# A change to a kernel

A Trainium2 kernel in raw Bass. Each change is traced through the code before it is run; then its result is given, and at the end why.

## The inputs

From the reference program:

~~~python
D_MODEL = 1024
BATCH = 1
SEQ = 1024
DEPTH = 2
DEC_BATCH = 8
DEC_SEQ = 8
PAST_LEN = 8192
PAGE_SIZE = 128
N_MIXERS = 2
N_ATT_LAYERS = (DEPTH + 1) // 2
N_DN_LAYERS = DEPTH // 2
EPS = 1e-6
N_HEADS = 8
HEAD_DIM = D_MODEL // N_HEADS
N_KV_HEADS = 2
GROUP = N_HEADS // N_KV_HEADS
ATT_WIDTH = N_HEADS * HEAD_DIM
IDX_HEADS = 8
IDX_DIM = 64
TOPK_MAX = 256
Q_BLOCK = 128
ATT_SIZES = (ATT_WIDTH, N_KV_HEADS * HEAD_DIM, N_KV_HEADS * HEAD_DIM, IDX_HEADS * IDX_DIM, IDX_DIM, IDX_HEADS, ATT_WIDTH)
ATT_IN = 2 * ATT_WIDTH + 2 * N_KV_HEADS * HEAD_DIM + IDX_HEADS * IDX_DIM + IDX_DIM + IDX_HEADS
DN_HEADS = 8
DN_DK = 128
DN_DV = 128
DN_WIDTH = DN_HEADS * DN_DV
CONV_W = 4
CONV_DIM = 2 * DN_HEADS * DN_DK + DN_WIDTH
CHUNK = 64
DN_IN = CONV_DIM + DN_WIDTH + 2 * DN_HEADS
kernel_name = 'dsa_gated_deltanet_hybrid_step'
_drawn_inputs = setup_inputs
def setup_inputs(seed: int = 0) -> dict:
    key = jax.random.key(seed)
    ks = jax.random.split(key, 24)
    n_pages = PAST_LEN // PAGE_SIZE
    n_pool = (5 * DEC_BATCH * n_pages) // 4
    def nrm(k, shape, scale=1.0):
        return scale * jax.random.normal(k, shape, jnp.float32)
    page_table = jax.random.permutation(ks[7], n_pool)[: DEC_BATCH * n_pages].reshape(DEC_BATCH, n_pages).astype(jnp.int32)
    dt = jnp.exp(jax.random.uniform(ks[20], (N_DN_LAYERS, DN_HEADS), jnp.float32, np.log(1e-3), np.log(1e-1)))
    return {
        'x_prompt': nrm(ks[0], (BATCH, SEQ, D_MODEL)),
        'x_sample': nrm(ks[1], (DEC_BATCH, DEC_SEQ, D_MODEL)),
        'cache_k': nrm(ks[2], (n_pool, PAGE_SIZE, N_ATT_LAYERS, N_KV_HEADS, HEAD_DIM)),
        'cache_v': nrm(ks[3], (n_pool, PAGE_SIZE, N_ATT_LAYERS, N_KV_HEADS, HEAD_DIM)),
        'cache_idx_k': nrm(ks[4], (n_pool, PAGE_SIZE, N_ATT_LAYERS, IDX_DIM)),
        'state_dn_S': nrm(ks[5], (DEC_BATCH, N_DN_LAYERS, DN_HEADS, DN_DK, DN_DV), 0.1),
        'state_dn_conv': nrm(ks[6], (DEC_BATCH, N_DN_LAYERS, CONV_W - 1, CONV_DIM)),
        'page_table': page_table,
        'att_norm': 1.0 + nrm(ks[8], (N_ATT_LAYERS, D_MODEL), 0.05),
        'att_w_in': nrm(ks[9], (N_ATT_LAYERS, D_MODEL, ATT_IN), D_MODEL ** -0.5),
        'att_q_gain': 1.0 + nrm(ks[10], (N_ATT_LAYERS, HEAD_DIM), 0.05),
        'att_k_gain': 1.0 + nrm(ks[11], (N_ATT_LAYERS, HEAD_DIM), 0.05),
        'att_ik_gain': 1.0 + nrm(ks[12], (N_ATT_LAYERS, IDX_DIM), 0.05),
        'att_w_out': nrm(ks[13], (N_ATT_LAYERS, ATT_WIDTH, D_MODEL), ATT_WIDTH ** -0.5),
        'dn_norm': 1.0 + nrm(ks[14], (N_DN_LAYERS, D_MODEL), 0.05),
        'dn_w_in': nrm(ks[15], (N_DN_LAYERS, D_MODEL, DN_IN), D_MODEL ** -0.5),
        'dn_conv_w': nrm(ks[16], (N_DN_LAYERS, CONV_W, CONV_DIM), CONV_W ** -0.5),
        'dn_A_log': jnp.log(jax.random.uniform(ks[17], (N_DN_LAYERS, DN_HEADS), jnp.float32, 1.0, 16.0)),
        'dn_dt_bias': dt + jnp.log(-jnp.expm1(-dt)),
        'dn_o_gain': 1.0 + nrm(ks[18], (N_DN_LAYERS, DN_DV), 0.05),
        'dn_w_out': nrm(ks[19], (N_DN_LAYERS, DN_WIDTH, D_MODEL), DN_WIDTH ** -0.5),
    }
def setup_inputs(seed=0):
    import zlib
    import numpy as np
    out = dict(_drawn_inputs(seed))
    spreads = {}
    factors = {'att_q_gain': 8.0}
    for name, (base, spread) in spreads.items():
        noise = np.random.default_rng([zlib.crc32(name.encode()), seed]).standard_normal(out[name].shape)
        drawn = base * np.exp(spread * noise) if base else spread * noise
        out[name] = __import__('jax').numpy.asarray(drawn.astype(out[name].dtype))
    for name, factor in factors.items():
        out[name] = (out[name] * factor).astype(out[name].dtype)
    return out
~~~

## The kernel

This version passes the check below. Parts that the changes do not touch are left out, as marked.

~~~python
from contextlib import ExitStack
import numpy as np
import concourse.bass as bass
from concourse import mybir
F32 = mybir.dt.float32
I32 = mybir.dt.int32
U32 = mybir.dt.uint32
ALU = mybir.AluOpType
ACT = mybir.ActivationFunctionType
AX = mybir.AxisListType
P = 128
DM = 1024
KT = DM // P
SEQ = 1024
NT = SEQ // P + 1
ROWS = NT * P
DB, DS = 8, 8
NS = DB * DS
# ... lines 19 to 22 left out
H, G, HD = 8, 2, 128
# ... lines 24 to 27 left out
NB = SEQ // P
FREE = TOPK // P
KM = [P * i * (i + 1) // 2 for i in range(NB + 1)]
CONV = 3072
CW_TAPS = 4
# ... lines 33 to 47 left out
RING = 8
# ... lines 49 to 63 left out
    def link(ins):
        n[0] += 1
        ins.then_inc(sem, 1)
        eng.wait_ge(sem, n[0])
# ... lines 68 to 122 left out
        self.keep, self.group, self.junk, self.sums, self.late, self.limit, self.nxt = keep, group, junk, sums, late, limit, nxt
# ... lines 124 to 164 left out
def index_project(nc, env):
    d, keep = env["dram"], env["keep"]
# ... lines 167 to 169 left out
    with ExitStack() as ctx:
        def sb(name, shape, dt=F32):
            return ctx.enter_context(nc.sbuf_tensor(name, shape, dt))
        def sem(name):
            return new_sem(nc, env, "ix_" + name)
# ... lines 175 to 206 left out
        xg_ok, ssx_ok, rsx_ok, tp_done, tp_evac = (sem(s) for s in ("xg_ok", "ssx_ok", "rsx_ok", "tp_done", "tp_evac"))
# ... lines 208 to 225 left out
        def _(sp):
            wv = d["att_w_in"].rearrange("l (k p) n -> p (l k) n", p=P)
# ... lines 228 to 534 left out
def sample_scores(nc, env):
    d, keep = env["dram"], env["keep"]
# ... lines 537 to 540 left out
    with ExitStack() as ctx:
        def sb(name, shape, dt=F32):
            return ctx.enter_context(nc.sbuf_tensor(name, shape, dt))
        def sem(name):
            return new_sem(nc, env, name)
# ... lines 546 to 575 left out
        def _(sp):
            sp.dma_start(cmn[:], d["c_new_causal"]).then_inc(loads, 16)
            wv = d["att_w_in"].rearrange("l (k p) n -> p (l k) n", p=P)
# ... lines 579 to 581 left out
        def _(pool):
            for n in range(RING, NGI * DB):
                gb, kb = divmod(n - RING, DB)
# ... lines 585 to 673 left out
def head_project(nc, env, between):
    d, keep = env["dram"], env["keep"]
    m, NC, ACC = NT, 5, 6
    QK = (H + G) * HD
    with ExitStack() as ctx:
        def sb(name, shape, dt=F32):
            return ctx.enter_context(nc.sbuf_tensor(name, shape, dt))
        def sem(name):
            return new_sem(nc, env, "hp_" + name)
# ... lines 683 to 694 left out
        rsh = sb("rsh", [P, 2, H + G])
# ... lines 696 to 698 left out
        acc = ctx.enter_context(nc.psum_tensor("acc", [P, ACC, 512], F32))
        ident, xnT, wa, kT, kTn, v_nat, rsx = (keep[k] for k in ("ident", "xnT", "w_kvq", "kT", "kT_new", "v_nat", "rsx"))
        wa_in, wb_in = env["wa_in"], [sem(f"wb_in{c}") for c in range(3)]
        const_in, gains_ok, pool_chain, qsc_ok = sem("const_in"), sem("gains_ok"), sem("pool_chain"), sem("qsc_ok")
        tp_done, tp_evac, mm_done, raw_ok, ssh_ok, rsh_ok, acc_rd, nat_ok = (
            sem(s) for s in ("tp_done", "tp_evac", "mm_done", "raw_ok", "ssh_ok", "rsh_ok", "acc_rd", "nat_ok"))
# ... lines 705 to 750 left out
        def _(sp):
            wv = d["att_w_in"].rearrange("l (k p) n -> p (l k) n", p=P)
# ... lines 753 to 767 left out
            def first_block():
                blk, row = keep["first_blk"], slice(P, 2 * P)
# ... lines 770 to 840 left out
        def _(act):
            wv = d["att_w_in"].rearrange("l (k p) n -> p (l k) n", p=P)
# ... lines 843 to 995 left out
    keep = env["keep"]
# ... lines 997 to 999 left out
        link = state.setdefault("link", chain(dve, sem))
# ... lines 1001 to 1010 left out
def prompt_attend(nc, env, between):
    d, keep = env["dram"], env["keep"]
# ... lines 1013 to 1017 left out
    with ExitStack() as ctx:
        def sb(name, shape, dt=F32):
            return ctx.enter_context(nc.sbuf_tensor(name, shape, dt))
        def sem(name):
            return new_sem(nc, env, name)
# ... lines 1023 to 1025 left out
        rs = sb("rs_blk", [P, H])
# ... lines 1027 to 1034 left out
        x1_in, ss_ok, rs_ok, xn_ok = [env["stores"]["dx_in0"], env["stores"]["dx_in1"]], *(env["stores"][k] for k in ("dss_ok", "drs_ok", "dxn_ok"))
        gx_in = sem("gx_in")
        half_ok = sem("half_pa")
        once = env["stores"]["pa_once"]
# ... lines 1039 to 1043 left out
        tp_done = sem("tpb_done")
# ... lines 1045 to 1106 left out
        def _(pool):
            link = chain(pool, pch)
            link(pool.memset(mhalf[:], -0.5))
            def gated(k):
                i, u = divmod(k, 2)
                hh = slice(4 * u, 4 * u + 4)
                v = og[:, i % 2, 512 * u:512 * (u + 1)]
                if u == 0:
                    pool.wait_ge(g_in[i % 2], 16 * (i // 2 + 1))
                pool.wait_ge(o_taken, 4 * k + 4)
                link(pool.tensor_tensor(v, v, gate[:, i % 2, 512 * u:512 * (u + 1)], ALU.mult))
                pool.wait_ge(ri_ok, k + 1)
                v = v.rearrange("p (h e) -> p h e", e=HD)
                pool.tensor_tensor(v, v, ri[:, hh].unsqueeze(2).broadcast_to([P, 4, HD]), ALU.mult).then_inc(og_ok, 1)
# ... lines 1121 to 1315 left out
def dn_inputs(nc, env, between):
    d, keep = env["dram"], env["keep"]
# ... lines 1318 to 1320 left out
    with ExitStack() as ctx:
        def sb(name, shape, dt=F32):
            return ctx.enter_context(nc.sbuf_tensor(name, shape, dt))
        def sem(name):
            return new_sem(nc, env, name)
# ... lines 1326 to 1330 left out
        go = sb("gain_o", [P, HD])
        th = sb("tanh_z", [P, 2, DM])
        gz = sb("gz", [P, 2, DM])
        ss, rs = keep["dn_ss"], keep["dn_rs"]
        mhalf = sb("mhalf_dn", [P, 1])
        acc_ch, mm_ch = keep["acc_ch"], env["mm_ch"]
        tpb = acc_ch[:].rearrange("p a (b c) -> p a b c", b=4)
        acc = ctx.enter_context(nc.psum_tensor("acc_dn", [P, 6, 512], F32))
        ba, al, dtb, w_ch, cw_n = (keep[k] for k in ("ba", "a_log", "dt_bias", "w_ch", "conv_w_nat"))
        junk = w_ch[:, WR, :, :].rearrange("p k n -> p (k n)")
        once = sem("dn_once")
        wz_in = [env["stores"]["wz_in0"], sem("wz_in1"), sem("wz_in2")]
        x_in = [env["stores"]["dx_in0"], env["stores"]["dx_in1"], sem("dx_in2")]
        y_out = [env["stores"][f"y1_out{u}"] for u in range(2)]
        ss_ok, rs_ok, xn_ok = (env["stores"][k] for k in ("dss_ok", "drs_ok", "dxn_ok"))
        tp_done, tp_evac = sem("dtp_done"), sem("dtp_evac")
        mm_done, th_ok, gz_ok, ba_ok = sem("dmm_done"), sem("dth_ok"), sem("dgz_ok"), sem("dba_ok")
# ... lines 1348 to 1361 left out
        def gated(n):
            return 2 * n + 2 if n < 2 else 4 * (n // 2) + 3 + n % 2
# ... lines 1364 to 1505 left out
        def _(act):
# ... lines 1507 to 1535 left out
            for p in range(1, PAIRS):
# ... lines 1537 to 1552 left out
                act.wait_ge(gz_ok, n - 1)
                act.activation(th[:, 0, 0:512], bank(p, 0), ACT.Silu).then_inc(th_ok, 1)
# ... lines 1555 to 1567 left out
            ins.then_inc(ba_ok, 1)
        @block.vector
        def _(dve):
# ... lines 1571 to 1593 left out
            def norm(n):
                dve.wait_ge(rs_ok, n + 1)
                dve.scalar_tensor_tensor(x[n % XR], x[n % XR], rs[:, n % 2, :], gx, ALU.mult, ALU.mult).then_inc(xn_ok, 1)
# ... lines 1597 to 1611 left out
            def inputs():
                dve.wait_ge(wz_in[0], 16)
                dve.wait_ge(wz_in[1], 16)
# ... lines 1615 to 1624 left out
            def part2(p):
# ... lines 1626 to 1632 left out
                dve.wait_ge(gz_ok, n)
                dve.tensor_tensor(th[:, 1, 512:1024], u2, p5, ALU.add).then_inc(c22_ok, 1)
            def out12(p):
                dve.wait_ge(prod, made(p, 5))
                dve.wait_ge(u1_ok, p)
                dve.tensor_tensor(th[:, 0, 512:1024], u1, bank(p, 2), ALU.add).then_inc(c12_ok, 1)
            def out21(p):
                dve.wait_ge(prod, made(p, 6))
                dve.tensor_tensor(th[:, 1, 0:512], u2, bank(p, 0), ALU.subtract).then_inc(c21_ok, 1)
# ... lines 1642 to 1679 left out
            t1, t2 = keep["w_out_s"][:, half1, :], keep["w_out_s"][:, half2, :]
# ... lines 1681 to 1692 left out
def conv_attend(nc, env, between):
    d, keep = env["dram"], env["keep"]
    ident, xT, kTn, cw, og = (keep[k] for k in ("ident", "xT", "kT_new", "conv_w", "og_s"))
    top_v, top_i = keep["top_v"], keep["top_i"]
    w, cw_n, ba, al, dtb = (keep[k] for k in ("w_ch", "conv_w_nat", "ba", "a_log", "dt_bias"))
    beta, g_dec = keep["beta"][:, 1:, :], keep["g"][:, 1:, :]
    NCH = CONV // P
    YR = 3
# ... lines 1701 to 1728 left out
    with ExitStack() as ctx:
        def sb(name, shape, dt=F32):
            return ctx.enter_context(nc.sbuf_tensor(name, shape, dt))
        def sem(name):
            return new_sem(nc, env, name)
        t1 = sb("t1_g", [P, NB, H])
# ... lines 1735 to 1742 stand in the diff
        sel = keep["sel"]
        key, phys = sel["key"], sel["phys"]
        bias = sb("slot_bias", [NS, TOPK])
        seln = sb("sel_new", [NS, DS])
        selb = sb("sel_bias", [NS, 4, DS])
        hit = keep["scores"][0:NS, 0:DS * TOPK].rearrange("p (s k) -> p s k", k=TOPK)
# ... lines 1749 to 1758 left out
        vg = keep["home"][:, 0:VR * 512].rearrange("p (r c e) -> p r c e", c=2, e=256)
        kg_more = keep["home"][:, VR * 512:].rearrange("p (r c e) -> p r c e", c=2, e=256)
# ... lines 1761 to 1765 left out
        wo = [keep["w_out_s"][:], keep["scores"][:, 0:H * 512].rearrange("p (h n) -> p h n", h=H)]
        ws = keep["home"][:].rearrange("p (a k n) -> p a k n", a=2, k=KT)
        wo_in, ws_in = ([env["stores"][f"{k}{i}"] for i in range(2)] for k in ("wo_s_in", "ws_in"))
        xs_in, ys_done = env["stores"]["xs_in"], env["stores"]["ys_done"]
# ... lines 1770 to 1773 left out
        rs = sb("rs", [P, 1])
        pTn = sb("pT_new", [32, 2, P])
        o_s = sb("o_rows", [P, G * HD])
        acc, mm = keep["acc_ch"], env["mm_ch"]
        acc2 = ctx.enter_context(nc.psum_tensor("acc_ch2", [P, 512], F32))
        bank = (acc[:, 0, :], acc[:, 1, :], acc2[:])
# ... lines 1780 to 1785 left out
        half1, half2 = slice(0, 4), slice(4, 8)
# ... lines 1787 to 1792 left out
        ga, gb, ach = sem("g_act"), sem("g_dve"), sem("g_chain_act")
        cw_t, zero_ok, x_ok, tail_ok, tail_t, nb_ok, conv_ok, silu_ok = (
            sem("ch_" + s) for s in ("cw_t", "zero_ok", "x_ok", "tail_ok", "tail_t", "nb_ok", "conv_ok", "silu_ok"))
        st = [env["stores"][f"qkv_out{u}"] for u in range(YR)]
        nb_out = env["stores"]["nb_out"]
        dch = sem("dve_chain_ch")
        mk_in, row_t, row_ok, mask_done, mask_ok = (sem("sel_" + s) for s in ("mk_in", "row_t", "row_ok", "mask_done", "mask_ok"))
# ... lines 1800 to 1802 left out
        pad_ok, qTq_ok, gT_done, gT_ok, kT_done, kT_ok, dot_done, lg_done, mx_ok, ex_ok, pr_ok, pt_done, pt_ok, v_read, os_ok, ot_done, o_ok = (
            sem("sa_" + s) for s in ("pad_ok", "qTq_ok", "gT_done", "gT_ok", "kT_done", "kT_ok", "dot_done", "lg_done", "mx_ok", "ex_ok", "pr_ok", "pt_done", "pt_ok", "v_read", "os_ok", "ot_done", "o_ok"))
# ... lines 1805 to 1808 left out
        def _(sp):
            wv = d["dn_w_in"].rearrange("l (k p) n -> p (l k) n", p=P)
            def load(c):
                if 4 <= c < 6:
                    sp.wait_ge(mm, 2 * (c - 3))
# ... lines 1814 to 1816 left out
                sp.dma_start(weights(c), wv[:, :, c * P:(c + 1) * P]).then_inc(w_in[c % 4], 16)
            load(3)
            sp.dma_start(keep["dn_gain"][:], d["dn_norm_cols"]).then_inc(env["stores"]["dg_in"], 16)
# ... lines 1820 to 1826 left out
            def store(c):
                sp.wait_ge(silu_ok, c + 1)
                sp.dma_start(d["qkv_d"][c][:, P:], y[:, c % YR, :]).then_inc(st[c % YR], 16)
# ... lines 1830 to 1846 left out
            sp.wait_ge(prod, made(PAIRS - 1, 6))
            sp.dma_start(keep["w_more_s"], wv[:, :, 1024:1536]).then_inc(env["stores"]["ws_in2"], 16)
            store(NCH - 2)
# ... lines 1850 to 1856 stand in the diff
        def _(pool):
            pool.memset(xp[:, :, 0:CW_TAPS - 1], 0.0).then_inc(zero_ok, 1)
            def keys(j):
# ... lines 1860 to 1870 left out
            pool.wait_ge(row_ok, 1)
            for j in range(NS + QT + AHEAD):
# ... lines 1873 to 1876 left out
                if j == 2:
                    pool.memset(qpad[:], 0.0).then_inc(pad_ok, 1)
                if j == 6:
                    pool.memset(ppad[:], 0.0).then_inc(pad_ok, 1)
# ... lines 1881 to 1883 left out
        def _(pe):
# ... lines 1885 to 1895 left out
            def mask(t):
                pe.wait_ge(mask_ok, t + 1)
                pe.wait_ge(row_ok, 1)
# ... lines 1899 to 1940 left out
            def weigh(n):
                t, r = divmod(n, STRIPS)
                if r == 0:
# ... lines 1944 to 1946 left out
                    else:
                        pe.wait_ge(row_ok, 1)
# ... lines 1949 to 1993 left out
            for s in range(2):
                if s == 1:
                    pe.wait_ge(x_ok, 1)
                for q in range(2):
                    for k in range(4 * q, 4 * q + 4):
                        ins = pe.matmul(bank[2 - 2 * s], weights(1)[:, k, :], xT[:, k, s * 512:(s + 1) * 512], start=(k == 0), stop=(k == KT - 1))
                    if q == 1:
                        ins.then_inc(mm, 1)
# ... lines 2002 to 2041 left out
        def _(act):
            def take_half(c, s):
                act.wait_ge(mm, 2 * c + s + 1)
# ... lines 2045 to 2047 left out
                if s == 1:
                    act.wait_ge(x_ok, 2 * c + 2)
                    act.copy(tail[:, :, c], xp[:, c, SEQ:]).then_inc(tail_ok, 1)
            def tails(i):
                act.wait_ge(c12_ok, i)
                act.copy(tail[:, :, 2 * i], xp[:, 0, SEQ:]).then_inc(tail_ok, 1)
                act.wait_ge(c22_ok, i)
                act.copy(tail[:, :, 2 * i + 1], xp[:, 1, SEQ:]).then_inc(tail_ok, 1)
# ... lines 2056 to 2136 left out
        def _(dve):
# ... lines 2138 to 2140 left out
            def conv(c):
                i = c // 2
                if c < 2:
                    dve.wait_ge(x_ok, 2 * (c + 1))
                elif c % 2 == 0:
                    dve.wait_ge(c11_ok, i)
                    dve.wait_ge(c12_ok, i)
                else:
                    dve.wait_ge(c22_ok, i)
                    dve.wait_ge(c21_ok, i)
                if c >= YR:
                    dve.wait_ge(st[c % YR], 16 * (c // YR))
                out = y[:, c % YR, :]
                for i in range(4):
                    tap = cw[:, i * NCH + c:i * NCH + c + 1]
                    src = xp[:, c % 2, i:i + SEQ]
                    if i == 0:
                        ins = dve.tensor_scalar(out, src, tap, None, ALU.mult)
                    else:
                        ins = dve.scalar_tensor_tensor(out, src, tap, out, ALU.mult, ALU.add)
                    if i < 3:
                        link(ins)
                ins.then_inc(conv_ok, 1)
# ... lines 2164 to 2204 left out
            def row_numbers():
                dve.wait_ge(row_t, 1)
                dve.tensor_copy(rowidx[:].rearrange("p a b -> p (a b)"), op[:, 0:2 * NS]).then_inc(row_ok, 1)
# ... lines 2208 to 2226 left out
            def queries():
                dve.wait_ge(loads, 64)
                dve.wait_ge(pad_ok, 1)
# ... lines 2230 to 2245 left out
            def normed(t):
                dve.wait_ge(ex_ok, t + 1)
                link(dve.reciprocal(rs[:], rs[:]))
                dve.tensor_scalar(pr[:], pr[:], rs[:], None, ALU.mult).then_inc(pr_ok, 1)
            def copy_probs(t):
# ... lines 2251 to 2253 left out
                else:
                    dve.wait_ge(pad_ok, 2)
# ... lines 2256 to 2259 left out
            def gated(t):
                dve.wait_ge(ot_done, t + 1)
                for g in range(G):
                    hh = slice(g * GRP, (g + 1) * GRP)
                    ins = dve.tensor_tensor(og[:, hh, t * QT:(t + 1) * QT], lgt[:, g * HD:(g + 1) * HD].rearrange("p (q h) -> p h q", h=H)[:, hh, :],
                                            gT[g][:, :, t * QT:(t + 1) * QT], ALU.mult)
                ins.then_inc(o_ok, 1)
# ... lines 2267 to 2280 left out
            def step_sizes():
                link(dve.tensor_tensor(t1[:], ba[:, :, H:], dtb[:].unsqueeze(1).broadcast_to([P, NB, H]), ALU.add))
                dve.scalar_tensor_tensor(t2[:], t1[:], -1.0, t1[:], ALU.mult, ALU.max).then_inc(gb, 1)
            def decays():
                dve.wait_ge(ga, 1)
                link(dve.tensor_scalar(beta, beta, 1.0, None, ALU.add))
                link(dve.reciprocal(beta, beta))
                dve.wait_ge(ga, 2)
# ... lines 2289 to 2300 left out
            dve.wait_ge(mm, 4)
# ... lines 2302 to 2305 left out
            for i in range(1, PAIRS):
# ... lines 2307 to 2324 left out
                conv(2 * i)
                beside(pair_point(i, 6))
                out21(i)
            conv(NCH - 1)
# ... lines 2329 to 2334 left out
def dn_sample(nc, env):
    d, keep = env["dram"], env["keep"]
    ident, cw = keep["ident"], keep["conv_w"]
    NCH = CONV // P
    SEG = CW_TAPS - 1 + DS
    NB3 = DB * (CW_TAPS - 1)
    CG = 8
    NG = NCH // CG
    NR = CONV // 512
    with ExitStack() as ctx:
        def sb(name, shape, dt=F32):
            return ctx.enter_context(nc.sbuf_tensor(name, shape, dt))
        def sem(name):
            return new_sem(nc, env, "sm_" + name)
        HW = 256
        WS = 3
        wz = sb("w_z_s", [P, KT, DM])
        w_ba = sb("w_ba_s", [P, KT, 16])
        home = keep["home"][:].rearrange("p (a k n) -> p a k n", a=2, k=KT)
# ... lines 2354 to 2360 stand in the diff
        mhalf = sb("mhalf_s", [NS, 1])
        ba = sb("ba_s", [NS, 16])
        al = sb("a_log_s", [NS, H])
        dtb = sb("dt_bias_s", [NS, H])
        t1 = sb("t1_gs", [NS, H])
        t2 = sb("t2_gs", [NS, H])
        xp = sb("x_pad_s", [P, NCH, DB, SEG])
# ... lines 2368 to 2374 stand in the diff
        tps = ctx.enter_context(nc.psum_tensor("tp_s", [P, 512], F32))
        bps = ctx.enter_context(nc.psum_tensor("ba_ps", [P, 512], F32))
        acc = ctx.enter_context(nc.psum_tensor("acc_s", [P, 2, 512], F32))
# ... lines 2378 to 2387 stand in the diff
        ga, gb, ach, dch, pch = (sem(s) for s in ("ga", "gb", "act_chain", "dve_chain", "pool_chain"))
        nb_out, front_in, q1_in = (env["stores"][k] for k in ("nbs_out", "front_in", "q1_in"))
        block = ctx.enter_context(nc.Block())
        wv = d["dn_w_in"].rearrange("l (k p) n -> p (l k) n", p=P)
        @block.sync
        def _(sp):
            def load(u):
# ... lines 2395 to 2416 stand in the diff
            link(pool.memset(mhalf[:], -0.5))
            link(pool.memset(th[NS:, :], 0.0))
            link(pool.memset(keep["qkv_t0"][:, :, NS:], 0.0))
            link(pool.memset(beta[NS:, 0, :], 0.0))
            pool.memset(g[NS:, 0, :], 0.0).then_inc(pad_ok, 1)
            pool.wait_ge(ss_ok, 1)
            link(pool.tensor_scalar(ss[:], ss[:], 1.0 / DM, EPS, ALU.mult, ALU.add))
# ... lines 2424 to 2442 stand in the diff
                ins = pe.transpose(tps[:, k * NS:(k + 1) * NS], x[0:NS, k * P:(k + 1) * P], ident[0:NS, 0:NS])
            ins.then_inc(tp_done, 1)
            def buffers():
                pe.wait_ge(cb_in, 16)
# ... lines 2447 to 2449 left out
            def project(u):
                pe.wait_ge(w_in[u % WS], 16 * (u // WS + 1))
                if u >= 2:
                    pe.wait_ge(row_ok, u - 1)
                for k in range(KT):
                    for h in range(2):
                        ins = pe.matmul(acc[h * NS:(h + 1) * NS, u % 2, 0:HW], xT[:, k, :], w[u % WS][:, k, h * HW:(h + 1) * HW],
                                        start=(k == 0), stop=(k == KT - 1))
                ins.then_inc(mm, 1)
            def turn(u):
                pe.wait_ge(row_ok, u + 1)
# ... lines 2461 to 2464 left out
                for i in range(2):
                    ins = pe.transpose(dst[:, i], nat[:, u * HW + i * P:u * HW + (i + 1) * P], ident[:])
                if u % 2 == 1:
                    ins.then_inc(tr_done, 1)
            def steps():
                pe.wait_ge(wb_in, 16)
                for k in range(KT):
# ... lines 2472 to 2479 stand in the diff
            pe.wait_ge(xT_ok, 1)
            for u in range(NR):
                project(u)
                if u == 1:
# ... lines 2484 to 2490 stand in the diff
        def _(act):
            act.activation(junk, x[0:NS, :], ACT.Square, accum_out=ss[:]).then_inc(ss_ok, 1)
# ... lines 2493 to 2496 left out
            act.wait_ge(rs_ok, 3)
# ... lines 2498 to 2503 left out
            def row(u):
                act.wait_ge(mm, u + 1)
                act.mul(nat[:, u * HW:(u + 1) * HW], acc[:, u % 2, 0:HW], rs[:]).then_inc(row_ok, 1)
            def columns(n):
                act.wait_ge(tr_done, n + 1)
                act.copy(xp[:, n * CG:(n + 1) * CG, :, 3:], cbp[:, n % 2, :].rearrange("p (c b t) -> p c b t", b=DB, t=DS)).then_inc(x_ok, 1)
            def squash(n):
                act.wait_ge(conv_ok, n + 1)
                act.activation(thc[:, n * CG:(n + 1) * CG, :], y[:, n * CG:(n + 1) * CG, :], ACT.Tanh).then_inc(tanh_ok, 1)
            row(0)
            row(1)
            buffers()
# ... lines 2516 to 2536 stand in the diff
        def _(dve):
            link = chain(dve, dch)
            dve.wait_ge(env["stores"]["dg_in"], 16)
            dve.wait_ge(tp_done, 1)
            dve.tensor_tensor(xT[:], tps[:].rearrange("p (k t) -> p k t", k=KT), keep["dn_gain"][:].unsqueeze(2).broadcast_to([P, KT, NS]), ALU.mult).then_inc(xT_ok, 1)
            dve.wait_ge(rs_ok, 1)
# ... lines 2543 to 2549 stand in the diff
                cs = slice(n * CG, (n + 1) * CG)
                out = y[:, cs, :].rearrange("p c (b t) -> p c b t", b=DB)
                for i in range(4):
                    tap = cw[:, i * NCH + n * CG:i * NCH + (n + 1) * CG].unsqueeze(2).unsqueeze(3).broadcast_to([P, CG, DB, DS])
                    if i == 0:
                        link(dve.tensor_tensor(out, xp[:, cs, :, 0:DS], tap, ALU.mult))
                    else:
                        v = tp[:, i % 2, :, :]
                        link(dve.tensor_tensor(v.rearrange("p c (b t) -> p c b t", b=DB), xp[:, cs, :, i:i + DS], tap, ALU.mult))
                        ins = dve.tensor_tensor(y[:, cs, :], y[:, cs, :], v, ALU.add)
                        if i < 3:
                            link(ins)
                ins.then_inc(conv_ok, 1)
            def gated(n):
# ... lines 2564 to 2589 stand in the diff
    HG = H // 2
    BS = 16
    with ExitStack() as ctx:
        def sb(name, shape, dt=F32):
            return ctx.enter_context(nc.sbuf_tensor(name, shape, dt))
        def sem(name):
            return new_sem(nc, env, "sc_" + name)
        wo = keep["home"][:].rearrange("p (h n) -> p h n", h=H)
        S = sb("S_p", [P, H, HD])
        Ss = [keep["w_out_s"][:].rearrange("p a (b v) -> p (a b) v", v=HD), keep["S_s"][:]]
        qkv, gz, y = ([keep[f"{k}{i}"] for i in range(2)] for k in ("qkv_t", "gz_t", "y_t"))
        sq = keep["home"][:].rearrange("p (h b m) -> p h b m", h=H, b=DB)
# ... lines 2602 to 2652 left out
        front_in, q1_in, gy1_in, ss_in = (env["stores"][k] for k in ("front_in", "q1_in", "gy1_in", "ss_in"))
# ... lines 2654 to 2660 left out
        rn_ok, kd_ok, kraw_ok, sqk_ok = sem("rn_ok"), sem("kd_ok"), sem("kraw_ok"), sem("sqk_ok")
        dec_ok, eq_ok, rk_ok = sem("dec_ok"), sem("eq_ok"), sem("rk_ok")
        blk_out, blk_in, inv_ok, TT_ok, T_ok, diag_ok = (sem(s) for s in ("blk_out", "blk_in", "inv_ok", "TT_ok", "T_ok", "diag_ok"))
# ... lines 2664 to 2669 stand in the diff
        STEPS = (1, 2)
        EARLY = 6
        PAIRS = DB // 2
        def lnum(n, l):
            return l if n == 0 else n + 2
        def strip(b):
            return slice(32 * b, 32 * b + 32)
# ... lines 2677 to 2760 left out
        def write_blocks(eng, n, first, last):
            for b in range(first, last):
                q = slice(b * BS, (b + 1) * BS)
                eng.dma_start(d["blk_d"][n - 1, :, q, :].rearrange("h i c -> i h c"), A[q, :, q]).then_inc(blk_out, 16)
        def spread(eng, w, dst):
            return eng.tensor_tensor(dst.rearrange("p h (b c) -> p h b c", c=BS), pk[:, w, :, :].unsqueeze(2).broadcast_to([P, H, 2, BS]),
                                     b16[:].rearrange("p (b c) -> p b c", c=BS).unsqueeze(1).broadcast_to([P, H, 2, BS]), ALU.mult)
        block = ctx.enter_context(nc.Block())
        @block.sync
        def _(sp):
            def load_qkv(n):
                sp.dma_start(qkv[n % 2][:], d["qkv_d"][:, :, n * P:(n + 1) * P].rearrange("c e t -> e c t")).then_inc(in_[n % 2], 16)
# ... lines 2773 to 2778 left out
                sp.dma_start(d["y_all"][n * P:(n + 1) * P, :], y[n % 2][:]).then_inc(st[n % 2], 16)
            def blocks_in(n):
                sp.wait_ge(a_dve, ra.turn["kk", n, 1])
# ... lines 2782 to 2787 stand in the diff
            sp.dma_start(y[1][:], d["y1_d"][P:2 * P, :]).then_inc(gy1_in, 16)
            for n in range(NT):
                if n + 1 < NT:
# ... lines 2791 to 2816 left out
        def _(pe):
# ... lines 2818 to 2962 left out
                ins.then_inc(fa, 1)
            def read_state(n):
# ... lines 2965 to 2970 stand in the diff
                            hh = HG * r + h
                            for j in range(PAIRS):
# ... lines 2973 to 2987 left out
            def past_state(n, what, r):
# ... lines 2989 to 2993 left out
                for h in range(HG):
                    hh = HG * r + h
                    ins = pe.matmul(b4((what, n, r))[:, h, :], qkv[n % 2][:, (H if what == "kS" else 0) + hh, :], S[:, hh, :], start=True, stop=True)
# ... lines 2997 to 3107 left out
        def _(act):
# ... lines 3109 to 3224 left out
            def sampled_keys(n, first, end):
# ... lines 3226 to 3229 left out
                for j in range(first, end):
                    if j >= 2:
                        act.wait_ge(fb, rb.filled(("Sn", 0, j - 2 + PAIRS, 1)))
                    act.mul(kdm[j % 2][0:NS], kd[0:NS, 0, :, :], pair[0:NS, j:j + 1]).then_inc(kdm_ok, 1)
# ... lines 3234 to 3270 left out
        def _(pool):
            link = chain(pool, pch)
            def norm_in(n):
# ... lines 3274 to 3279 stand in the diff
                link(pool.tensor_scalar(ssk[:, p, H:], ssk[:, p, H:], EPS, None, ALU.add))
                link(pool.tensor_tensor(rqk[:, p, H:], ssk[:, p, H:], mhalf[:], ALU.pow))
                link(pool.tensor_tensor(br[:, p, :], beta[:, n, :], rqk[:, p, H:], ALU.mult))
# ... lines 3283 to 3293 left out
            pool.tensor_tensor(gsel[:], g[:, 0, :].unsqueeze(1).broadcast_to([P, DB, H]), bsel[:].unsqueeze(2).broadcast_to([P, DB, H]), ALU.mult).then_inc(gsel_ok, 1)
# ... lines 3295 to 3303 left out
            def off_diagonal(n, l):
                pool.tensor_tensor(L[:, lnum(n, l) % 2, :, :], A[:], lev[:, l, :].unsqueeze(1).broadcast_to([P, H, P]), ALU.mult).then_inc(L_ok, 1)
# ... lines 3306 to 3312 left out
            def base(n):
# ... lines 3314 to 3319 left out
                spread(pool, 1, TT32).then_inc(TT_ok, 1)
# ... lines 3321 to 3337 left out
        def _(dve):
# ... lines 3339 to 3349 left out
            def prep(n):
# ... lines 3351 to 3360 left out
                for r in range(2):
                    dve.wait_ge(fa, ra.filled(("R", n, r)))
                    dve.tensor_tensor(dec[:, hs(r), :], a4(("R", n, r)), m1c[:, k, :].unsqueeze(1).broadcast_to([P, HG, P]), ALU.add).then_inc(dec_ok, 1)
                for r in range(2):
                    dve.tensor_tensor(qk[:, p, hs(r), :], a4(("R", n, r)), m2c[:, k, :].unsqueeze(1).broadcast_to([P, HG, P]), ALU.add).then_inc(a_dve, 1)
# ... lines 3366 to 3396 left out
            def corners(n):
                dve.wait_ge(pk_in[0], 16 * n)
                spread(dve, 0, T32).then_inc(T_ok, 1)
# ... lines 3400 to 3482 left out
            def gated(n, r):
                p = n % 2
                if r == 0:
                    dve.wait_ge(rso_ok, n + 1)
                    if n == 1:
                        dve.wait_ge(gy1_in, 32)
                    if n >= 2:
                        dve.wait_ge(gz_in[p], loads(n))
                for h in range(HG * r, HG * r + HG):
                    ins = dve.scalar_tensor_tensor(o[:, h, :], o[:, h, :], rso[:, h:h + 1], gz[p][:, h * HD:(h + 1) * HD], ALU.mult, ALU.mult)
                ins.then_inc(og_ok if r else half_ok, 1)
# ... lines 3494 to 3581 left out
def build(nc, d):
    with ExitStack() as ctx:
        def sb(name, shape, dt=F32, c=ctx):
            return c.enter_context(nc.sbuf_tensor(name, shape, dt))
        keep = {"ident": sb("ident", [P, P]), "beta": sb("beta", [P, NT, H]), "g": sb("g", [P, NT, H])}
        stores = {k: ctx.enter_context(nc.semaphore(k)) for k in (
            "st0", "st1", "ik_out0", "ik_out1", "ik_out2", "iwl_out", "pa_once", "wz_in0", "dx_in0", "dx_in1", "dss_ok", "drs_ok", "dxn_ok", "wo_s_in0", "wo_s_in1", "xs_in", "dg_in", "ws_in0", "ws_in1", "ws_in2", "ys_done", "front_in", "q1_in", "gy1_in", "ss_in", "nbs_out", "extract", "y1_out0", "y1_out1", "z_out0", "z_out1",
            "qkv_out0", "qkv_out1", "qkv_out2", "qkv_out3", "qkv_out4", "qkv_out5", "nb_out", "y2_out0", "y2_out1", "s_out")}
        env = {"dram": d, "keep": keep, "stores": stores, "sems": []}
# ... lines 3591 to 3637 left out
        keep["acc_ch"] = ch_psum.enter_context(nc.psum_tensor("acc_ch", [P, 2, 512], F32))
# ... lines 3639 to 3690 left out
~~~

## The check

Each version is built for the chip and then run in the instruction-level simulator with its race detector on. The run must end, and the outputs must be finite and agree with the reference within bounds. A version can fail by a data race, a semaphore race, a deadlock, NaN or inf, wrong values, a read of memory that it has not written, or a refusal by the build. The simulator fills memory that was never written with NaN and refuses most reads of bytes that still belong to an earlier tile.

## Change 1, to the kernel above

~~~diff
--- before.py
+++ after.py
@@ -1735,8 +1735,8 @@
         t2 = sb("t2_g", [P, NB, H])
         xp = sb("x_pad", [P, 2, 3 + SEQ])
         tail = sb("tail", [P, 3, NCH])
+        y = sb("y_ch", [P, YR, SEQ])
         nb = sb("new_buf", [3 * NCH, P])
-        y = sb("y_ch", [P, YR, SEQ])
         sums = sb("weight_sums", [P, 4, 4, P])
         t4 = sb("input_sum4", [P, 4, 512])
         p1, p5, u1, u2 = (sb(k, [P, 512]) for k in ("prod1", "prod5", "u1_ch", "u2_ch"))
@@ -1850,7 +1850,6 @@
             store(NCH - 1)
             sp.wait_ge(nb_ok, 1)
             sp.dma_start(d["newbuf_p"].rearrange("i (c p) -> (i c) p", p=P), nb[:]).then_inc(nb_out, 16)
-            sp.wait_ge(nb_out, 16)
             for s in st:
                 sp.wait_ge(s, 16 * NCH // YR)
         @block.gpsimd
@@ -2354,7 +2353,8 @@
         w = [home[:, 0], home[:, 1], keep["w_more_s"]]
         x, th = keep["y_t0"], keep["gz_t0"]
         th2 = sb("tanh_pair", [P, 512])
-        go = sb("gain_o_s", [NS, HD])
+        go = sb("gain_o_s", [P, HD])
+        zg = sb("z_gain", [P, 512])
         xT = sb("xT_s", [P, KT, NS])
         ss = sb("ss_s", [NS, 1])
         rs = sb("rs_s", [P, 1])
@@ -2368,7 +2368,7 @@
         y = keep["qkv_t0"][:, :, 0:NS]
         tp = sb("tap_s", [P, 2, CG, NS])
         thc = sb("tanh_s", [P, NCH, NS])
-        nat = sb("rows_s", [P, NR * HW])
+        nat = keep["w_out_s"][:].rearrange("p h n -> p (h n)")[:, 0:NR * HW]
         cb_n = sb("conv_buf_s", [NB3, CONV])
         junk = th[0:NS, :]
         yp = keep["acc_ch"]
@@ -2378,10 +2378,10 @@
         cbp = ctx.enter_context(nc.psum_tensor("cb_ps", [P, 2, 512], F32))
         beta, g = keep["beta"], keep["g"]
         once = sem("once")
-        wz_in, cb_in, wb_in = sem("wz_in"), sem("cb_in"), sem("wb_in")
+        wz_in, cb_in, wb_in = [sem("wz_in0"), sem("wz_in1")], sem("cb_in"), sem("wb_in")
         w_in = [env["stores"]["ws_in0"], env["stores"]["ws_in1"], env["stores"]["ws_in2"]]
         rsh = sb("rs_half_s", [P, 1])
-        ss_ok, rs_ok, go_ok, tp_done, xT_ok = (sem(s) for s in ("ss_ok", "rs_ok", "go_ok", "tp_done", "xT_ok"))
+        ss_ok, rs_ok, tp_done, xT_ok = (sem(s) for s in ("ss_ok", "rs_ok", "tp_done", "xT_ok"))
         z_done, ba_done, th_ok, z_rd, gz_ok, ba_ok = (sem(s) for s in ("z_done", "ba_done", "th_ok", "z_rd", "gz_ok", "ba_ok"))
         cb_done, cb_ok, mm, x_ok, conv_ok, tanh_ok, silu_ok = (sem(s) for s in ("cb_done", "cb_ok", "mm", "x_ok", "conv_ok", "tanh_ok", "silu_ok"))
         row_ok, tr_done, pad_ok = (sem(s) for s in ("row_ok", "tr_done", "pad_ok"))
@@ -2395,22 +2395,28 @@
                 if u >= WS:
                     sp.wait_ge(mm, u - WS + 1)
                 sp.dma_start(w[u % WS], wv[:, :, u * 512:(u + 1) * 512]).then_inc(w_in[u % WS], 16)
+            def load_gates(u):
+                sp.dma_start(wz[:, 4 * u:4 * u + 4, :], wv[:, 4 * u:4 * u + 4, CONV:CONV + DM]).then_inc(wz_in[u], 16)
+            def store_rows(first, end):
+                sp.wait_ge(row_ok, end)
+                for i in range(CW_TAPS - 1):
+                    for h in range(2):
+                        t = h * NS + DS - CW_TAPS + 1 + i
+                        sp.dma_start(d["newbuf_s"].rearrange("(b i) (n h j) -> i h b n j", b=DB, h=2, j=HW)[i, h, :, first:end, :],
+                                     nat[t:(h + 1) * NS:DS, first * HW:end * HW].rearrange("b (n j) -> b n j", j=HW)).then_inc(nb_out, 16)
             sp.dma_start(cb_n[:], d["state_dn_conv"].rearrange("b l i n -> (b l i) n")).then_inc(cb_in, 16)
-            sp.dma_start(go[:], d["dn_o_gain"][0:1, :].partition_broadcast(NS)).then_inc(once, 16)
+            load_gates(0)
+            sp.dma_start(go[:], d["dn_o_gain"][0:1, :].partition_broadcast(P)).then_inc(once, 16)
             sp.dma_start(al[:], d["dn_A_log"][0:1, :].partition_broadcast(NS)).then_inc(once, 16)
             sp.dma_start(dtb[:], d["dn_dt_bias"][0:1, :].partition_broadcast(NS)).then_inc(once, 16)
             sp.dma_start(w_ba[:], wv[:, :, CONV + DM:CONV + DM + 16]).then_inc(wb_in, 16)
             for u in range(3, NR):
                 load(u)
-            sp.dma_start(wz[:], wv[:, :, CONV:CONV + DM]).then_inc(wz_in, 16)
+            load_gates(1)
+            sp.wait_ge(env["stores"]["nb_out"], 16)
             sp.dma_start(keep["qkv_t1"][:], d["qkv_d"][:, :, P:2 * P].rearrange("c e t -> e c t")).then_inc(q1_in, 16)
-            sp.wait_ge(row_ok, NR)
-            for i in range(CW_TAPS - 1):
-                for h in range(2):
-                    t = h * NS + DS - CW_TAPS + 1 + i
-                    sp.dma_start(d["newbuf_s"].rearrange("(b i) (n h j) -> i h b n j", b=DB, h=2, j=HW)[i, h],
-                                 nat[t:(h + 1) * NS:DS, :].rearrange("b (n j) -> b n j", j=HW)).then_inc(nb_out, 16)
-            sp.wait_ge(nb_out, 32 * (CW_TAPS - 1))
+            store_rows(0, NR // 2)
+            store_rows(NR // 2, NR)
         @block.gpsimd
         def _(pool):
             link = chain(pool, pch)
@@ -2424,19 +2430,8 @@
             pool.tensor_tensor(rs[0:NS, :], ss[:], mhalf[:], ALU.pow).then_inc(rs_ok, 1)
             pool.wait_ge(rs_ok, 2)
             pool.tensor_scalar(rsh[:], rs[:], 0.5, None, ALU.mult).then_inc(rs_ok, 1)
-            pool.wait_ge(mm, NR)
+            pool.wait_ge(mm, NR - 1)
             link(pool.memset(keep["home"][:], 0.0))
-            pool.wait_ge(silu_ok, 2)
-            spread = keep["home"][:].rearrange("p (h b w t) -> p h b w t", h=H, b=DB, w=2)
-            for b in range(DB):
-                t = slice(b * DS, (b + 1) * DS)
-                for w, first in ((0, H), (1, 0)):
-                    link(pool.tensor_copy(spread[:, :, b, w, t], y[:, first:first + H, t]))
-            pool.wait_ge(go_ok, 1)
-            for c in range(2):
-                v = th[0:NS, c * 512:(c + 1) * 512].rearrange("p (h e) -> p h e", h=H // 2)
-                pool.wait_ge(z_rd, c + 1)
-                pool.tensor_tensor(v, v, go[:].unsqueeze(1).broadcast_to([NS, H // 2, HD]), ALU.mult).then_inc(gz_ok, 1)
         @block.tensor
         def _(pe):
             for k in range(KT):
@@ -2472,8 +2467,9 @@
                     ins = pe.matmul(bps[0:NS, 0:16], xT[:, k, :], w_ba[:, k, :], start=(k == 0), stop=(k == KT - 1))
                 ins.then_inc(z_done, 1)
             def gates():
-                pe.wait_ge(wz_in, 16)
                 for k in range(KT):
+                    if k % 4 == 0:
+                        pe.wait_ge(wz_in[k // 4], 16)
                     for h in range(2):
                         ins = pe.matmul(yp[h * NS:(h + 1) * NS, 0, :], xT[:, k, :], wz[:, k, h * 512:(h + 1) * 512], start=(k == 0), stop=(k == KT - 1))
                 ins.then_inc(z_done, 1)
@@ -2484,7 +2480,8 @@
                     buffers()
                 if u >= 1:
                     turn(u - 1)
-            steps()
+                if u == 3:
+                    steps()
             turn(NR - 1)
             gates()
         @block.scalar
@@ -2516,21 +2513,21 @@
             row(2)
             columns(0)
             row(3)
+            act.wait_ge(z_done, 1)
+            act.mul(ba[:], bps[0:NS, 0:16], rs[0:NS, :]).then_inc(ba_ok, 1)
             row(4)
             columns(1)
-            row(5)
-            squash(0)
-            columns(2)
-            act.wait_ge(z_done, 1)
-            act.mul(ba[:], bps[0:NS, 0:16], rs[0:NS, :]).then_inc(ba_ok, 1)
-            squash(1)
-            squash(2)
             act.wait_ge(gb, 1)
             act.activation(beta[0:NS, 0, :], ba[:, 0:H], ACT.Exp, scale=-1.0).then_inc(ga, 1)
             act.activation(al[:], al[:], ACT.Exp)
             act.activation(t2[:], t2[:], ACT.Exp, scale=-1.0).then_inc(ach, 1)
             act.wait_ge(ach, 1)
             act.activation(t2[:], t2[:], ACT.Ln, bias=1.0).then_inc(ga, 1)
+            row(5)
+            squash(0)
+            columns(2)
+            squash(1)
+            squash(2)
             act.wait_ge(z_done, 2)
             act.activation(th2[:], yp[:, 0, :], ACT.Tanh, scale=rsh[:]).then_inc(th_ok, 1)
         @block.vector
@@ -2543,7 +2540,7 @@
             dve.tensor_copy(rs[NS:, :], rs[0:NS, :]).then_inc(rs_ok, 1)
             dve.wait_ge(once, 48)
             dve.wait_ge(rs_ok, 3)
-            dve.tensor_scalar(go[:], go[:], rsh[0:NS, :], None, ALU.mult).then_inc(go_ok, 1)
+            link(dve.tensor_scalar(go[:], go[:], rsh[:], None, ALU.mult))
             def conv(n):
                 dve.wait_ge(x_ok, n + 1)
                 dve.wait_ge(cb_ok, 1)
@@ -2564,26 +2561,33 @@
                 cs = slice(n * CG, (n + 1) * CG)
                 dve.wait_ge(tanh_ok, n + 1)
                 dve.scalar_tensor_tensor(y[:, cs, :], thc[:, cs, :], 1.0, y[:, cs, :], ALU.add, ALU.mult).then_inc(silu_ok, 1)
-            for n in range(NG):
-                conv(n)
-                if n >= 1:
-                    gated(n - 1)
-            gated(NG - 1)
-            dve.wait_ge(ba_ok, 1)
-            dve.wait_ge(pad_ok, 1)
-            b0, g0 = beta[0:NS, 0, :], g[0:NS, 0, :]
-            link(dve.tensor_tensor(t1[:], ba[:, H:], dtb[:], ALU.add))
-            dve.scalar_tensor_tensor(t2[:], t1[:], -1.0, t1[:], ALU.mult, ALU.max).then_inc(gb, 1)
-            dve.wait_ge(ga, 1)
-            link(dve.tensor_scalar(b0, b0, 1.0, None, ALU.add))
-            link(dve.reciprocal(b0, b0))
-            dve.wait_ge(ga, 2)
-            link(dve.scalar_tensor_tensor(t1[:], t1[:], 0.0, t2[:], ALU.max, ALU.add))
-            link(dve.scalar_tensor_tensor(g0, t1[:], -1.0, al[:], ALU.mult, ALU.mult))
+            def steps():
+                dve.wait_ge(ba_ok, 1)
+                link(dve.tensor_tensor(t1[:], ba[:, H:], dtb[:], ALU.add))
+                dve.scalar_tensor_tensor(t2[:], t1[:], -1.0, t1[:], ALU.mult, ALU.max).then_inc(gb, 1)
+            def rates():
+                dve.wait_ge(ga, 1)
+                dve.wait_ge(pad_ok, 1)
+                b0, g0 = beta[0:NS, 0, :], g[0:NS, 0, :]
+                link(dve.tensor_scalar(b0, b0, 1.0, None, ALU.add))
+                link(dve.reciprocal(b0, b0))
+                dve.wait_ge(ga, 2)
+                link(dve.scalar_tensor_tensor(t1[:], t1[:], 0.0, t2[:], ALU.max, ALU.add))
+                link(dve.scalar_tensor_tensor(g0, t1[:], -1.0, al[:], ALU.mult, ALU.mult))
+            conv(0)
+            steps()
+            conv(1)
+            rates()
+            gated(0)
+            conv(2)
+            gated(1)
+            gated(2)
             dve.wait_ge(th_ok, 1)
+            link(dve.tensor_tensor(zg[:].rearrange("p (h e) -> p h e", e=HD), yp[:, 0, :].rearrange("p (h e) -> p h e", e=HD),
+                                   go[:].unsqueeze(1).broadcast_to([P, H // 2, HD]), ALU.mult))
             dve.wait_ge(ss_ok, 1)
             for c in range(2):
-                dve.scalar_tensor_tensor(th[0:NS, c * 512:(c + 1) * 512], th2[c * NS:(c + 1) * NS, :], 1.0, yp[c * NS:(c + 1) * NS, 0, :], ALU.add, ALU.mult).then_inc(z_rd, 1)
+                dve.scalar_tensor_tensor(th[0:NS, c * 512:(c + 1) * 512], th2[c * NS:(c + 1) * NS, :], 1.0, zg[c * NS:(c + 1) * NS, :], ALU.add, ALU.mult).then_inc(z_rd, 1)
 def dn_scan(nc, env):
     d, keep = env["dram"], env["keep"]
     ident, beta, g = keep["ident"], keep["beta"], keep["g"]
@@ -2664,6 +2668,7 @@
         inv_out, pk_in = [sem("inv_out0"), sem("inv_out1")], [sem("pk_in0"), sem("pk_in1")]
         sq_ok, ssr_ok, rso_ok, og_ok, kdm_ok, gsel_ok, s_zero, pair_ok = (
             sem(s) for s in ("sq_ok", "ssr_ok", "rso_ok", "og_ok", "kdm_ok", "gsel_ok", "s_zero", "pair_ok"))
+        spread_ok = sem("spread_ok")
         st = [env["stores"][f"y2_out{u}"] for u in range(2)]
         s_out = env["stores"]["s_out"]
         dch, pch = sem("dve_chain"), sem("pool_chain")
@@ -2782,6 +2787,7 @@
                 write_blocks(sp, n, 0, NB // 2)
                 sp.wait_ge(blk_out, 16 * NB * n)
                 sp.dma_start(Bb[:, 0:BS * BS], d["blk_d"][n - 1].rearrange("h (b i) c -> (h b) (i c)", b=NB)).then_inc(blk_in, 16)
+            sp.wait_ge(env["stores"]["nbs_out"], 16 * 12)
             for b in range(2):
                 sp.dma_start(Ss[b], d["state_dn_S"].rearrange("b l h e v -> e (b l h) v")[:, 4 * b * H:4 * (b + 1) * H, :]).then_inc(ss_in, 16)
             sp.dma_start(gz[1][:], d["z_d"][P:2 * P, :]).then_inc(gy1_in, 16)
@@ -2965,6 +2971,7 @@
                 p = n % 2
                 if n == 0:
                     pe.wait_ge(ss_in, 32)
+                    pe.wait_ge(spread_ok, 2 * DB)
                     for r in range(2):
                         rb.claim(pe, ("XS", n, r))
                         for h in range(HG):
@@ -3274,6 +3281,12 @@
                 if n != 1:
                     key_norms(n)
                     query_norms(n)
+                if n == 0:
+                    blocks = keep["home"][:].rearrange("p (h b w t) -> p h b w t", h=H, b=DB, w=2)
+                    for b in range(DB):
+                        t = slice(b * DS, (b + 1) * DS)
+                        for w, c in ((0, H), (1, 0)):
+                            pool.tensor_copy(blocks[:, :, b, w, t], qkv[0][:, c:c + H, t]).then_inc(spread_ok, 1)
             def key_norms(n):
                 p = n % 2
                 pool.wait_ge(a_dve, ra.turn["kt", n, 1])
~~~

### Trace

1. The diff, hunk by hunk.
- conv_attend: `y_ch` is allocated before `new_buf`, and `sp.wait_ge(nb_out, 16)` goes.
- dn_sample buffers: `go` becomes [P, HD], `zg` [P, 512] is new, and `nat` becomes the first NR*HW columns of `w_out_s`.
- dn_sample semaphores: `wz_in` becomes two and `go_ok` goes.
- sync: `load_gates(0/1)`, `store_rows`, a wait on `nb_out` before the `qkv_t1` load, and no final wait on `nbs_out`.
- gpsimd: memset of `home` after `mm` NR-1; the spread into `home` and the `go` product go.
- tensor: `gates` waits per half; `steps` moves to u == 3.
- scalar: the `ba`, `beta` and `t2` work moves between rows.
- vector: `steps`/`rates` are split, and `zg` is made before the final product.
- dn_scan: `spread_ok`, a wait for 192 on `nbs_out`, a PE wait for 2*DB, and 16 pool copies.

2. Constants. CONV = 3072, so NR = 6, NCH = 24, NG = 3, HW = 256, NS = 64. `nat` needs 6*256 = 1536 columns. `Ss[0]` and `wo[0]` use `w_out_s` as [P, 8, 512], 4096 columns. It fits. Space in dn_sample falls by 6144 and grows by 2048 bytes.

3. Does the `new_buf` store outlive its bytes? Its DMA reads `nb` after conv_attend ends, and the first wait is now before the `qkv_t1` load. Sizes in conv_attend: t1 256, t2 256, xp 8216, tail 288, so `nb` used to begin about 9016 bytes after `t1_g`; now 12288 bytes of `y_ch` come first and it begins at about 21304. If `qkv_t0` and `qkv_t1` (12288 bytes each) start where `t1_g` did, `nb` moves out of `qkv_t0`, which pool memsets early, into `qkv_t1` (12288 to 24576), whose only printed writer in dn_sample is the guarded DMA. If instead `wz` starts there, about 21304 lies in its second half, and `load_gates(1)` comes before the wait. The allocations that decide are left out (lines 3591 to 3690). The printed lines show no overlap with anything unguarded; a risk remains. The `y_ch` stores are still waited for: `16 * NCH // YR` = 128.

4. `nat` in `w_out_s`. The printed earlier users are `t1, t2` of dn_inputs and `wo[0]` in conv_attend, both in earlier phases. Act writes `nat` by `row(u)`, PE reads it in `turn`, and DMA reads it in `store_rows`. The next writer is the `Ss[0]` load, after `sp.wait_ge(env["stores"]["nbs_out"], 16 * 12)`. Two calls times 3*2 DMAs give 12, so 192 is the full sum. The Trainium skill's DMA page warns that an intermediate count of a shared semaphore proves nothing; the wait takes the full total, so it closes.

5. `store_rows(0, 3)` waits `row_ok` 3 and reads columns 0 to 767; act meanwhile writes columns from 768. `store_rows(3, 6)` waits 6. For h = 0, t = 5+i and rows t:64:8 give 8 rows; for h = 1, t = 69+i up to 128 gives 8. Destination [8, 3, 256] matches the source. Destinations are disjoint. Closed.

6. `home` memset at `mm` 5. Do weights still sit in `home`? w[0] and w[1] are in `home`, w[2] is `w_more_s`. Unit 5 uses 5 % 3 = 2. Units 3 and 4 used `home` and are counted in mm = 5. No later load goes there. Closed.

7. Moved `steps`. PE: at u = 3, `project(3)` needs `row_ok` 2, `turn(2)` needs 3, then `steps` waits `wb_in`, whose DMA is issued before any waiting load. Act: row 0, row 1, buffers, row 2, columns(0) (tr_done 1 after turn(1)), row 3, then `z_done` 1. No cycle. If `buffers` uses `bps`, act's buffer reads precede row(2), hence row_ok 3, hence `steps`.

8. Next: act row(4) needs mm 5, and `project(4)` needs row_ok 3; columns(1) needs turn(3), row_ok 4. Act then waits `gb`: dve runs conv(0) (x_ok 1), then steps (ba_ok), and increments `gb`. conv(1) needs x_ok 2, already issued. `rates` needs ga 1 and 2 from act, and `pad_ok`, which pool raises before its first wait shown. Then row(5) (project(5) needs row_ok 4), squash(0) (conv_ok 1), columns(2) (turn(5), row_ok 6), squash(1) (conv_ok 2), squash(2) (conv_ok 3). dve: gated(0), conv(2), gated(1), gated(2). Squash(2) waits only on conv(2), which waits on columns(2), `cb_ok` and gated(0). No cycle.

9. Data of the early step-size work. `dtb` and `al` are covered by dve's `once` 48 before `gb`. `t2` from dve reaches act by `gb`, and returns by ga 2. `beta` returns by ga 1. `t1` writes are linked. The convolution and its gate still meet through conv_ok and tanh_ok.

10. Gates. `wz_in[k // 4]` is waited at k = 0 and 4, 16 each, matching `4*u:4*u+4`. `gates` is still last on PE.

11. `zg`. `go[:]` times `rsh[:]` uses all 128 rows of both; `rsh[:]` comes from all of `rs`, and rs_ok 3 is waited. It is linked. `zg` reads one PSUM tensor and one SBUF tensor, which the PSUM page permits. Act's Tanh read of the bank has finished by `th_ok`, so no collision. The link orders `zg` before the final product. That product has inputs `th2` and `zg` both starting at partition 0 or both at 64: the same quadrant, so the VectorE hang condition does not hold. Value: (tanh+1)·z·gain·rs/2, the old product regrouped.

12. Removed pool block. Its waits on `silu_ok`, `go_ok`, `z_rd` go with it; no printed line still waits on `go_ok` or `gz_ok` in dn_sample. `th` and `y` are now finished by dve, to be read in dn_scan after the block ends.

13. New spread. `qkv[0]` is `qkv_t0`, whose first 64 columns are `y`. Slices [P, 8, 8] on both sides. Keys H..2H go to w = 0 and queries 0..8 to w = 1, as before. `home` is 8*8*2*64 = 8192 columns, matching `sq` with m = 128. Zeros came from the linked memset. The count is 8*2 = 16 = `2 * DB`, and PE waits for it before XS.

14. Could that wait deadlock? The copies follow `key_norms(0)` and `query_norms(0)`; the former waits `a_dve` for the "kt" round. If PE ran read_state(0) before that round, it would stop. PE's call order is left out, so only risk is recorded. Is `qkv[0]` scaled in place first? Printed lines fold norms into `br` and `rqk`, and kS uses `qkv` directly, so raw values are expected. The reload of `qkv[0]` for n = 2 is in left-out lines; if it waits for PE work behind read_state(0), PE's wait on `spread_ok` orders the copies before it.

15. Weighing. No printed line shows a certain fault. The riskiest access is the unfinished `new_buf` store: the guard sits exactly at the `qkv_t1` load, and the reorder shifts `nb` by one `y_ch`, consistent with landing in that buffer. `nat` in `w_out_s` closes at the wait for 192, the spread at `2 * DB`. The forecast is a pass, with a data race over `nb` the main alternative.

Verdict before the run: it passes the check (chance of passing: 74 in 100).

### Result

The version passed the check. It also gave the right result on a Trainium2 chip.

## Why change 1 passed

A near version failed with a data race:

~~~text
PsumBankConflict: PSUM bank conflict (core 0): DVE READ(acc_ch) and the earlier Activation READ(acc_ch) both use PSUM bank 0, partitions 0-31, and nothing orders them: the earlier instruction is Activation instruction #961 and engine DVE is only synchronized with Activation instructions through #960.
Prior Instruction I-10956 : ACT Activation wait:S[sm_z_done]>=2 out=[dt.float32@tanh_pair_set:[[512, 128], [1, 512]]] in=[dt.float32@acc_ch_set:[[1024, 128], [1, 512]], 0, dt.float32@rs_half_s_set:[[1, 128], [1, 1]], 0] func=ActivationFunctionType.Tanh  update:S[sm_th_ok]++1
[cut]
~~~

From that version to this one:

~~~diff
--- before.py
+++ after.py
@@ -2583,8 +2583,7 @@
             gated(1)
             gated(2)
-            dve.wait_ge(z_done, 2)
+            dve.wait_ge(th_ok, 1)
             link(dve.tensor_tensor(zg[:].rearrange("p (h e) -> p h e", e=HD), yp[:, 0, :].rearrange("p (h e) -> p h e", e=HD),
                                    go[:].unsqueeze(1).broadcast_to([P, H // 2, HD]), ALU.mult))
-            dve.wait_ge(th_ok, 1)
             dve.wait_ge(ss_ok, 1)
             for c in range(2):
~~~

The riskiest spot is bank 0 of `acc_ch`. After `gates()` fills it, two engines read it: Activation in `act.activation(th2[:], yp[:, 0, :], ACT.Tanh, scale=rsh[:]).then_inc(th_ok, 1)` and VectorE in the new `zg` product. Both wants are reads, so no value depends on their order, yet the PSUM page of the Trainium skill says any two of these engines on one bank and quadrant at once collide, reads against reads included.

The line that keeps it right is `dve.wait_ge(th_ok, 1)` ahead of the `zg` product: the increment rides on the Tanh itself, so the bank is free when VectorE starts. That Tanh waits `z_done` 2, so the matmuls are covered too.

The near version put `dve.wait_ge(z_done, 2)` there and left the `th_ok` wait until after `zg`. That orders VectorE behind TensorE only. The message shows it: the Tanh I-10956 is Activation instruction #961, VectorE is synchronized only through #960, and both read `acc_ch` bank 0. The message names bank and engines but not the VectorE instruction; it is the `zg` product, the only VectorE read of `yp` in dn_sample after the change and the only one ahead of the near version's `th_ok` wait. Before the change, the same wait stood ahead of VectorE's reads of `yp`. The near version on a chip: not run.

The trace in hindsight. The forecast was right. Step 11 decided it: "Act's Tanh read of the bank has finished by `th_ok`, so no collision" is the order whose loss the near version's message reports.

Recounted: 12 stores times 16 give 192; 256 + 256 + 8216 + 288 = 9016, plus 12288 is 21304; 8 times 2 copies give 16; 8*8*2*64 = 8192.

Step 3 on where `nb` lands and step 14 on PE's call order and the later reload rested on left-out lines; step 7 only supposed that `buffers` uses `bps`. The pass settles for the checker that no race or deadlock arises from these. The last step ranked `nb` as riskiest, where this near run shows the PSUM read.

To carry over. When a change adds a VectorE read of a PSUM bank that ScalarE also reads, check that the two reads are ordered, for example by VectorE's wait on the ScalarE read's own completion increment; a wait on the matmul that fills the bank for both reads does not by itself order them.
